# A change to a kernel

A Trainium2 kernel in raw Bass. Each change is traced through the code before it is run; then its result is given, and at the end why.

## The inputs

From the reference program:

~~~python
D_MODEL = 1024
BATCH = 1
SEQ = 512
DEPTH = 1
GRID_W = 64
HEAD_DIM = 64
N_HEADS_DIL = 8
N_HEADS_NA = 8
WIDTH_DIL = N_HEADS_DIL * HEAD_DIM
WIDTH_NA = N_HEADS_NA * HEAD_DIM
DIL_PATTERNS = ((128, 1), (512, 4), (2048, 16))
QUERY_BLOCK = 64
NA_ROWS_MAX = 8
NA_COLS = 16
T5_BUCKETS = 32
T5_MAX_DISTANCE = 1024
D_FF = 2816
CONV_WIDTH = 3
RMS_EPS = 1e-6
IN_SPLITS = (WIDTH_DIL, WIDTH_DIL, WIDTH_DIL, WIDTH_NA, WIDTH_NA, WIDTH_NA, D_MODEL, D_MODEL)
IN_COLS = sum(IN_SPLITS)
DEPTH_2 = 2
CTX_LEN = 256
N_BRANCH = 3
BRANCH_W = 1024
Q_BLOCK = 128
EPS = 1e-6
ROPE_BASE = 10000.0
NEG_INF = -1e30
MLA_HEADS = 8
MLA_NOPE = 64
MLA_ROPE = 32
MLA_V = 128
MLA_Q_RANK = 384
MLA_KV_RANK = 256
DIFF_HEADS = 8
DIFF_HD = 64
DIFF_V = 2 * DIFF_HD
SWA_HEADS = 16
SWA_KV_HEADS = 4
SWA_GROUP = SWA_HEADS // SWA_KV_HEADS
SWA_HD = 64
WINDOW = 128
D_IN = sum(IN_SPLITS_2)
_drawn_inputs = setup_inputs
def setup_inputs(seed=0):
    out = dict(first_inputs(seed))
    for name, value in second_inputs(seed + 1).items():
        if name != "x":
            out[name + "_2"] = value
    return out
def setup_inputs(seed=0):
    import zlib
    import numpy as np
    out = dict(_drawn_inputs(seed))
    spreads = {}
    factors = {'g_mix': 8.0,
     'g_ffn': 3.898,
     'conv_b': 8.0,
     'g_final': 2.714,
     'b_mod_2': 5.188,
     'norm_g_2': 5.635,
     'mla_q_norm_2': 8.0,
     'mla_kv_norm_2': 8.0,
     'diff_lq1_2': 2.911,
     'diff_lk1_2': 8.0,
     'diff_lk2_2': 6.283,
     'diff_subln_2': 8.0,
     'swa_sink_2': 8.0,
     'final_norm_2': 2.865}
    for name, (base, spread) in spreads.items():
        noise = np.random.default_rng([zlib.crc32(name.encode()), seed]).standard_normal(out[name].shape)
        drawn = base * np.exp(spread * noise) if base else spread * noise
        out[name] = __import__('jax').numpy.asarray(drawn.astype(out[name].dtype))
    for name, factor in factors.items():
        out[name] = (out[name] * factor).astype(out[name].dtype)
    return out
~~~

## The kernel

This version passes the check below. Parts that the changes do not touch are left out, as marked.

~~~python
import math
from contextlib import ExitStack
import numpy as np
import concourse.bass as bass
from concourse import mybir
F32 = mybir.dt.float32
F32R = mybir.dt.float32r
ACT = mybir.ActivationFunctionType
ALU = mybir.AluOpType
AXX = mybir.AxisListType.X
D = 1024
NK = D // 128
LAT = 512
CTX = 256
TOK = LAT + CTX
# ... lines 16 to 26 left out
def shape_constants():
# ... lines 28 to 45 left out
    row, col = np.repeat(np.arange(8), 64), np.tile(np.arange(64), 8)
# ... lines 47 to 70 left out
class Stage:
    def __init__(self, kind, **kw):
        self.kind = kind
        self.p = kw
        self.base = {}
    def __getitem__(self, key):
        return self.p.get(key)
    def at(self, base):
        self.base = dict(base)
        return self
def evacs(s):
    return s["chunks"] if s["name"] in TWIN else s["subs"] * s["chunks"] // 2
TWIN = ("dil", "na", "swa",)
BOTH_FIRST = ("dil", "na", "diff", "swa",)
SCALED_LAST = ("swa",)
def plan():
# ... lines 87 to 92 left out
    for l in range(2):
        cq = l == 0
# ... lines 95 to 101 left out
        st += [Stage("merge", name="merge", r=1, subs=1, ctx=cq, l=l)]
        st += [Stage("swapre", **com)]
        st += [Stage("units", name="swa", n=8, nh=2, nn=0, subs=1, items=2 * ni, chunks=nc, unroll=1, **com)]
        st += [Stage("merge", name="merge", r=2, subs=1, ctx=cq, l=l)]
        st += [Stage("out", name="layer", ctx=cq, l=l)]
    st += [Stage("norm", what="final", nk=8, size=D, ctx=False), Stage("store")]
    now = {}
# ... lines 109 to 115 stand in the diff
    now["y"] = 1
    for i, s in enumerate(st):
        s.base = dict(now)
# ... lines 119 to 131 stand in the diff
            n, subs = s["n"], s["subs"]
            add(s, h=n * s["nh"], n=n * s["nn"], scores=n * subs * s["items"], maxed=n * subs * s["items"],
                exped=n * subs * s["items"], normed=n * subs * (1 if s["name"] in SCALED_LAST else s["items"]), rl_mm=n * (s["name"] in SCALED_LAST), transposed=n * subs * s["chunks"] * (2 if s["name"] in TWIN else 1),
                pt_act=n * evacs(s), pt_dve=n * evacs(s), o_done=n * subs, y=n * subs)
            add(s, rope_in=n, qk_low=n, **({} if s["first"] else dict(qk_high=n)))
# ... lines 137 to 175 left out
def program(nc, w, out, scratch_t5, scratch_na, rows_t5, rows_na):
    stages, totals = plan()
    ctx = ExitStack()
    with ctx:
        def sb(name, shape, dt=F32):
            return ctx.enter_context(nc.sbuf_tensor(name, shape, dt))
        XT = sb("xT", [128, NK, LAT])
        HR = sb("h_high", [128, NK, TOK], F32R)
        HL = sb("h_low", [128, NK, TOK], F32R)
# ... lines 185 to 194 left out
        WR = sb("w_high", [128, 2, NK, 128], F32R)
        WL = sb("w_low", [128, 2, NK, 128], F32R)
# ... lines 197 to 203 left out
        BT = YM[:, 16 * TOK:16 * TOK + 2 * 896].rearrange("p (h c) -> p h c", h=2)
        VB = sb("v", [128, 6, 256])
        Z = YM[:, 12 * TOK:13 * TOK]
        PP = sb("probs", [128, 5120])
# ... lines 208 to 210 left out
        ones = sb("ones", [128, 128])
# ... lines 212 to 223 left out
        SK = sb("sink", [128, 2, 16])
        NSK = sb("neg_sink", [128, 2, 16])
        REL = sb("rel_bias_and_one", [33, 8])
# ... lines 227 to 233 stand in the diff
        MX = sb("row_max", [128, 16])
        PS = ctx.enter_context(nc.psum_tensor("ps", [128, 4096], F32))
        def bank(b, n=512, lo=0):
            return PS[:, 512 * b + lo:512 * b + lo + n]
        SQ = PP[:, 0:2 * TOK].rearrange("p (s t) -> p s t", s=2)
        RS = PP[:, 2 * TOK:3 * TOK]
        TU = PP[:, 3 * TOK:5 * TOK].rearrange("p (s t) -> p s t", s=2)
        P4 = PP[:, 0:4 * TOK].rearrange("p (q t) -> p q t", q=4)
        PC = PP[:, 4 * TOK:4 * TOK + 2 * CTX].rearrange("p (q t) -> p q t", q=2)
        EB = PP[:, 4 * TOK + 2 * CTX:4 * TOK + 2 * CTX + 2 * TOK].rearrange("p (s t) -> p s t", s=2)
# ... lines 244 to 256 left out
        def sem(name):
            return ctx.enter_context(nc.semaphore(name))
        S = {k: sem("s_" + k) for k in totals if k not in ("h", "n")}
# ... lines 260 to 263 left out
        s_h = sem("s_split_done")
# ... lines 265 to 294 left out
        def cnt(s, key, t, per, off):
            return t * per + (s.base[key] + off)
# ... lines 297 to 320 left out
        def sp_setup(sp, s):
            def rows(dst0, tile, src):
# ... lines 323 to 366 left out
        def sp_stage(sp, s):
# ... lines 368 to 392 left out
                    def body(t, u, i):
                        load_plain(sp, s, t, 2, u, [((0, 288, 3), wuq[l][:, :, bass.ds(i * 96, 96)]),
                                                    ((288, 384, 2), wukv[l][:, :, bass.ds(i * 192, 192)])])
                        load_split(sp, s, t, 2, u, cols(win2[l], i * 128 + C_Z))
                    repeat(sp, 8, 2, body)
                elif name == "diff":
                    def body(t, u, i):
                        for j, c in enumerate((C_DQ, C_DK, C_DV, C_Z + 1024)):
                            load_split(sp, s, t, 4, j, cols(win2[l], i * 128 + c))
                    repeat(sp, 8, 1, body)
                else:
                    def body(t, u, i):
                        load_split(sp, s, t, 2, 1, cols(win2[l], i * 128 + C_Z + 2048))
                        load_split(sp, s, t, 2, 2, cols(win2[l], i * 128 + (C_SQ + 128)))
# ... lines 407 to 411 left out
                    def body(t, u, i):
                        for j in range(2):
                            if not (isinstance(i, int) and i + j == 0):
                                load_split(sp, s, t, 4, 2 * j, cols(win1, i * 128 + (3072 + 1024 * j)))
                            load_split(sp, s, t, 4, 2 * j + 1, [((slice(2 * a, 2 * a + 2), slice(0, 128)), (wbd, wbn)[j][:, 2 * a:2 * a + 2, bass.ds(i * 128, 128)])
                                                                for a in (1, 0)])
# ... lines 418 to 421 left out
                    def body(t, u, i):
                        load_split(sp, s, t, 4, 2 * u, cols(win2[l], i * 128 + (C_GM + 1024 * s["r"])))
                        load_split(sp, s, t, 4, 2 * u + 1, cols(wb2[l][s["r"]], i * 128))
# ... lines 425 to 435 left out
            elif k == "down":
                for b in range(22):
                    hf, kb = b % 2, b // 2
# ... lines 439 to 449 left out
        def act_high(act, s, t, per, off, nk=NK):
            k = raw_slot(s, t, per, off)
            g = s.base["h"] + off + (t * per if isinstance(t, int) else 2)
            if s["h_end"] is not None and isinstance(t, int) and g >= s["h_end"]:
                return
            act.wait_ge(s_raw[k], half(s, "h", t, per, off) * 32 + 32)
            if g >= 2:
                act.wait_ge(s_h, cnt(s, "h", t, per, off - 1))
            act.activation(WR[:, k, 0:nk], WRAW[:, k, 0:nk], ACT.Copy).then_inc(s_high, 1)
        def dve_low(dve, s, t, per, off, nk=NK):
            k = raw_slot(s, t, per, off)
            g = s.base["h"] + off + (t * per if isinstance(t, int) else 2)
            if s["h_end"] is not None and isinstance(t, int) and g >= s["h_end"]:
                return
            dve.wait_ge(s_high, cnt(s, "h", t, per, off + 1))
            nc.vector.tensor_tensor(WL[:, k, 0:nk], WRAW[:, k, 0:nk], WR[:, k, 0:nk].bitcast(F32), ALU.subtract).then_inc(s_low, 1)
        def mm(*a, **kw):
            return nc.tensor.matmul(*a, **kw)
        def split_steps(pe, s, t, per, off, m, groups, high=HR, low=HL, k0=0, nk=NK, ready=None, since=0):
# ... lines 469 to 471 left out
            for lo, n, ps in groups:
                for kc in range(nk):
                    if ready is not None and lo == 0:
                        pe.wait_ge(S[ready], s.base[ready] - since + k0 + kc + 1)
                    trio = [(WR[:, k, kc, 0:m], high[:, k0 + kc, lo:lo + n]), (WR[:, k, kc, 0:m], low[:, k0 + kc, lo:lo + n]),
                            (WL[:, k, kc, 0:m], high[:, k0 + kc, lo:lo + n])]
                    for j, (a, b) in enumerate(trio):
                        last = mm(ps, a, b, start=kc == 0 and j == 0, stop=kc == nk - 1 and j == 2)
                    if kc < nk - 1 or lo != groups[-1][0]:
                        yield
            last.then_inc(s_h, 1)
            yield
# ... lines 484 to 513 stand in the diff
                next(steps, None)
        def mod_parts(dst, wt, c):
            for kc in range(NK):
                j = 32 * (kc % 4)
                last = mm(dst[j:j + 32, :], CS[:, c, kc, :], wt(kc), start=kc < 4, stop=kc >= 4, skip_group_check=True)
            return last
        def mod_total(pe, s, t, per, off, col):
            pe.wait_ge(S["mod_copy"], cnt(s, "mod_copy", t, per, off + 1))
            mm(col, MP[:, :], PICK[:, :], start=True, stop=True).then_inc(S["mod_sum"], 1)
        def mod_block(pe, s, t, per, off, c, b, at=0):
            kk = plain_slot(s, t, per, off)
            pe_wait_plain(pe, s, t, per, off)
            mod_parts(bank(b, 128, at), lambda kc: WN[:, kk, 128 * kc:128 * kc + 128], c).then_inc(s_n, 1)
        def act_mod(act, s, t, per, off, b, at=0):
            act.wait_ge(s_n, cnt(s, "n", t, per, off + 1))
            act.activation(MP[:, :], bank(b, 128, at), ACT.Copy).then_inc(S["mod_copy"], 1)
# ... lines 530 to 535 left out
        def tgroups(b, ctxq, m=128):
            g = [(0, LAT, PS[0:m, 512 * b:512 * b + 512])]
            if ctxq:
                g.append((LAT, CTX, PS[0:m, 512 * b + 512:512 * b + 768]))
            return g
# ... lines 541 to 544 left out
        def near(j, qt):
            at = 2304 * j + (0, 512, 1152, 1792)[qt]
            return PP[:, at:at + 640]
        def items_of(s, i, sub):
            name, cq = s["name"], s["cq"]
            res = []
            if s["first"]:
                for qt in range(4):
                    for j in range(2):
                        b0 = 384 - 128 * qt
                        bias = BT[:, j, b0:b0 + 512]
# ... lines 556 to 573 left out
            rows = {"mla": [slice(0, 96)], "diff": [slice(0, 64), slice(64, 128)]}[name]
# ... lines 575 to 661 left out
        def act_exps(act, s, t, u, i, sub, splits, after=lambda idx: None):
# ... lines 663 to 677 left out
        def dve_softmax(dve, s, t, u, i, sub, splits, after=lambda idx: None):
# ... lines 679 to 687 left out
                    v.tensor_tensor_reduce(out=it["dst"], in0=src, in1=it["bias"], scale=1.0, scalar=-3.0e38, op0=ALU.add, op1=ALU.max,
                                           accum_out=MX[:, idx:idx + 1])
                    v.drain()
                    v.tensor_scalar(NM[:, idx:idx + 1], MX[:, idx:idx + 1], -1.0, None, ALU.mult).then_inc(S["maxed"], 1)
# ... lines 692 to 697 left out
                    v.tensor_reduce(NM[:, idx:idx + 1], src, AXX, ALU.max, negate=True).then_inc(S["maxed"], 1)
# ... lines 699 to 711 left out
                    v.tensor_scalar(it["dst"], it["dst"], RL[:, one], None, ALU.mult).then_inc(S["normed"], 1)
# ... lines 713 to 836 left out
        def evac_twin(eng, s, t, u, i, j, after=lambda c: None):
            n, per = s["chunks"], s["unroll"]
            chs = chunks_of(s, i, 0)
            for c in range(n):
                eng.wait_ge(S["transposed"], cnt(s, "transposed", t, per * 2 * n, 2 * u * n + 2 * c + j + 1))
                src, dst = turned(s, c, j, 128 * len(chs[c][j][0]))
# ... lines 843 to 847 left out
        def evac_pt(eng, s, t, u, i, sub, which, after=None):
# ... lines 849 to 860 left out
        def evac_cols(s, b, dst, cq, rows=slice(0, 128)):
# ... lines 862 to 866 left out
        def qk_steps(pe, s, t, u, i, ahead):
# ... lines 868 to 872 left out
            if name == "mla":
# ... lines 874 to 876 left out
                for lo, n, ps in tgroups(0, cq, 96):
                    for kc in range(3):
                        last = mm(ps, WN[:, k, 96 * kc:96 * kc + 96], M[:, kc, lo:lo + n], start=kc == 0, stop=kc == 2)
                        if kc == 2 and (lo > 0 or not cq):
                            last.then_inc(S["q_mm"], 1)
                        yield
                if ahead:
                    pe.wait_ge(S["z_ev"], cnt(s, "z_ev", t, ui, u))
                else:
                    pe_latent_spread(pe, s, 1, s.base["lat_ri"] - 2)
                    pe.wait_ge(S["lat_n"], s.base["lat_n"])
                for lo, n, ps in tgroups(2, True, 64):
                    for kc in range(2):
                        last = mm(ps, WN[:, k, 288 + 192 * kc:288 + 192 * kc + 64], M[:, 3 + kc, lo:lo + n], start=kc == 0, stop=kc == 1)
                        if lo == 0 or kc == 0:
                            yield
                last.then_inc(S["kv_ev"], 1)
                yield
            elif name == "swa":
# ... lines 896 to 902 stand in the diff
                    pe.wait_ge(S["z_ev"], cnt(s, "z_ev", t, ui, u))
                if ahead and s["first"]:
                    pe.wait_ge(S["qk_low"], cnt(s, "qk_low", t, ui, u))
                yield from split_steps(pe, s, t, s["nh"], 1, 128, tgroups(2, not s["first"]))
        def side_plan(s):
# ... lines 908 to 911 left out
            at = min([g for g in range(s["items"] // size) if done_by(s, q + k + v, g) >= q] + [s["items"]])
# ... lines 913 to 916 left out
        def pe_rope(pe, s, t, u, name):
            ui = s["unroll"]
            rows = 96 if name == "mla" else 128
# ... lines 920 to 965 left out
                pe_split(pe, s, t, 2, u, 128, tgroups(2, s["cq"]))
            elif name == "diff":
                pe_split(pe, s, t, 4, 3, 128, tgroups(2, s["cq"]))
# ... lines 969 to 973 left out
        def act_proj_qk(act, s, t, u, i, first=False):
# ... lines 975 to 1004 left out
        def act_qk_high(act, s, t, u, i):
# ... lines 1006 to 1010 left out
            rows = slice(0, 96) if name == "mla" else slice(0, 128)
# ... lines 1012 to 1017 left out
        def dve_qk_low(dve, s, t, u, i):
# ... lines 1019 to 1027 left out
            rows = slice(0, 96) if name == "mla" else slice(0, 128)
# ... lines 1029 to 1041 left out
            v.tensor_tensor(x, x, tmp, ALU.add).then_inc(S["roped"], 1)
            v.drain()
        def dve_proj_qk(dve, s, t, u, i, first=False):
# ... lines 1045 to 1064 left out
        def act_proj_v(act, s, t, u, i, first=False):
# ... lines 1066 to 1075 left out
        def dve_proj_v(dve, s, t, u, i, first=False):
# ... lines 1077 to 1086 left out
            nc.vector.tensor_copy(VB[:, 0:nt, 0:128], PS[:, 0:128 * nt].rearrange("p (a d) -> p a d", d=128)).then_inc(S["v_ev"], 1)
# ... lines 1088 to 1208 left out
                yield from split_steps(pe, s, t, 2, 1, 128, tgroups(2, s["cq"]))
# ... lines 1210 to 1217 left out
                yield from split_steps(pe, s, t, 2, u, 128, tgroups(2, s["cq"]))
# ... lines 1219 to 1485 left out
        def norm_source(s, kc):
            what = s["what"]
            x = XT[:, kc, :]
            if what in ("gfinal", "final"):
                v = (V_GFIN if what == "gfinal" else V_FN) + kc
                return [(x, 0, LAT, VT[:, v:v + 1], None)]
            if what in ("h1", "h2"):
                a, sh = (0, 0) if what == "h1" else (1, 24)
                return [(x, 0, LAT, AC[:, a, kc:kc + 1], MOD[:, sh + kc, 0:1])]
            l = s["l"]
            b = 48 + 24 * l + kc
            return [(x, 0, LAT, AC[:, 2 + 2 * l, kc:kc + 1], MOD[:, b, 0:1]),
                    (CT[:, kc, :], LAT, CTX, AC[:, 3 + 2 * l, kc:kc + 1], MOD[:, b, 1:2])]
        def pe_rows(pe, s):
            pe.wait_ge(S["ctx_in"], s.base["ctx_in"] + 32)
            for j in range(4):
                for e in range(2):
                    for a in range(2):
# ... lines 1504 to 1511 stand in the diff
            c = w["ctx_2"][0].rearrange("(a p) d -> p a d", p=128)
            for a in range(2):
                act.dma_start(SQ_ROWS[:, a, :], c[:, a, :]).then_inc(S["ctx_in"], 16)
        def tiles_of(ctx):
            return 6 if ctx else 4
        def norm_bank(s):
# ... lines 1518 to 1528 stand in the diff
                last = mm(ps, rows[:, tt:tt + 1].to_broadcast([128, 128]), ident[:, :], start=True, stop=True, skip_group_check=True)
            return last
# ... lines 1531 to 1605 stand in the diff
        def latent_tiles(s, g):
            return tiles_of(g == 1 or s["cq"])
        LROWS = ((0, 1, 2), (3, 4))
        LSQ = PP[:, 0:5 * TOK].rearrange("p (a t) -> p a t", a=5)
        def pe_latent(pe, s, g):
            for kc in LROWS[g]:
                pe.wait_ge(S["lat_sq"], s.base["lat_sq"] + kc + 1)
# ... lines 1613 to 1615 left out
            last.then_inc(S["lat_ss"], 1)
        def pe_latent_spread(pe, s, g, base):
            pe.wait_ge(S["lat_ri"], base + g + 1)
            pe_spread(4 + 2 * g, LT2[:, g, :], g == 1 or s["cq"]).then_inc(S["lat_sp"], 1)
        def act_square(act, s, j):
            act.wait_ge(S["mm_ev"], s.base["mm_ev"] + 8 + j + 1)
            n = TOK if j >= 3 or s["cq"] else LAT
            act.activation(LSQ[:, j, 0:n], M[:, j, 0:n], ACT.Square).then_inc(S["lat_sq"], 1)
# ... lines 1624 to 1632 left out
        def dve_latent(dve, s, g):
            v = nc.vector
            dve.wait_ge(S["lat_sp"], s.base["lat_sp"] + g + 1)
            for kc in LROWS[g]:
                at = (V_QN + 3 * s["l"] + kc) if g == 0 else (V_KVN + 2 * s["l"] + kc - 3)
# ... lines 1638 to 1642 left out
        def pe_stage(pe, s):
# ... lines 1644 to 1678 left out
            elif k == "merge":
                subs = s["subs"]
                nk = 4 if subs == 2 else 8
                def body(t, u, i):
                    for j in range(subs):
                        off = u * subs + j
                        gb = j if subs == 2 else 0
                        if s.base["tanh"] + off > 0 or not isinstance(t, int):
                            pe.wait_ge(S["tanh"], cnt(s, "tanh", t, 2, off if subs == 2 else u))
                        pe_split(pe, s, t, 4, 2 * off, 128, tgroups(gb, s["ctx"]))
                        if s.base["merged"] + off > 0:
                            pe.wait_ge(S["merged"], cnt(s, "merged", t, 2, off))
                        pe_split(pe, s, t, 4, 2 * off + 1, 128, tgroups(2 + gb, s["ctx"]), high=YH, low=YL, k0=4 * gb, nk=nk,
                                 ready="y_high" if isinstance(i, int) and i == 0 else None)
# ... lines 1693 to 1695 left out
                with pe.Fori(1, 8 // (2 // subs)) as t:
                    for u in range(2 // subs):
                        body(t, u, t * (2 // subs) + u)
# ... lines 1699 to 1723 stand in the diff
                def body(t, u, i):
                    for j in range(2):
# ... lines 1726 to 1732 stand in the diff
                            mod_total(pe, s, t, 4, 2 * u + j - 1, PS[:, bass.ds(i * 4 + (7 * 512 + 2 * j - 2), 2)])
                        mod_block(pe, s, t, 4, 2 * u + j, 1, 6)
                body(0, 0, 0)
                body(0, 1, 1)
                with pe.Fori(1, NF // 2) as t:
# ... lines 1738 to 1740 left out
            elif k == "down":
                for b in range(22):
                    hf, kb = b % 2, b // 2
# ... lines 1744 to 1746 left out
                    for m in range(4):
                        for a in range(2):
                            trio = [(WR[:, k, 4 * a + m], f_high(kb)[:, a]), (WR[:, k, 4 * a + m], f_low(kb)[:, a]), (WL[:, k, 4 * a + m], f_high(kb)[:, a])]
                            for e, (x, y) in enumerate(trio):
                                last = mm(bank(4 * hf + m), x, y, start=kb == 0 and a == 0 and e == 0, stop=kb == 10 and a == 1 and e == 2,
# ... lines 1752 to 1758 stand in the diff
                    pe_split(pe, s, 0, 0, j, m, tgroups(2 * (j % 2), s["cq"] or j >= 3, m))
                    if j == 3:
                        pe_latent(pe, s, 0)
                    if j == 4:
                        pe_latent_spread(pe, s, 0, s.base["lat_ri"])
                pe.wait_ge(S["mm_ev"], s.base["mm_ev"] + 8 + 6)
                mm(bank(2)[0:96, :], TAB["rot_mla"][:, :], Q[0:96, 0:LAT], start=True, stop=True).then_inc(S["rope_mm"], 1)
                pe_latent(pe, s, 1)
            elif k == "swapre":
                for j in range(4):
                    if j >= 2:
                        pe.wait_ge(S["mm_ev"], s.base["mm_ev"] + 8 + j - 1)
                        pe.wait_ge(S["k_out"], s.base["k_out"] + j - 1)
                    pe_split(pe, s, 0, 0, j, 128, tgroups(2 * (j % 2), True))
                for g in range(4):
                    if g == 0:
                        pe.wait_ge(S["mm_ev"], s.base["mm_ev"] + 8 + 4)
                    mm(bank(4 + g), TAB["rot_hd"][:, :], KB[:, g, 0:LAT], start=True, stop=True).then_inc(S["rope_mm"], 1)
# ... lines 1777 to 1781 left out
            elif k == "store":
                for kc in range(8):
                    a, hf = kc // 2, kc % 2
# ... lines 1785 to 1789 left out
        def act_stage(act, s):
# ... lines 1791 to 1811 left out
            elif k == "merge":
# ... lines 1813 to 1816 left out
                def body(t, u, i):
                    for j in range(subs):
                        off = u * subs + j
                        act_high(act, s, t, 4, 2 * off + 1, 4 if subs == 2 else 8)
                        if isinstance(i, int) and i + j == 0:
                            for kc in range(NK):
                                act.wait_ge(S["y_low"], s.base["y_low"] + kc + 1)
                                act.activation(YH[:, kc, 0:nn], YT[kc % 4][:, 0:nn].bitcast(F32), ACT.Copy).then_inc(S["y_high"], 1)
                        act.wait_ge(s_h, cnt(s, "h", t, 4, 2 * off + 1))
                        if s.base["merged"] + off >= 2 or not isinstance(t, int):
                            act.wait_ge(S["merged"], cnt(s, "merged", t, 2, off - 1))
                        for d, p in evac_cols(s, j if subs == 2 else 0, SQ[:, off % 2, :], s["ctx"]):
                            last = act.activation(d, p, ACT.Tanh, scale=0.5)
                        last.then_inc(S["tanh"], 1)
                        act_high(act, s, t, 4, 2 * off + 2)
# ... lines 1832 to 1834 left out
                with act.Fori(1, 8 // (2 // subs)) as t:
                    for u in range(2 // subs):
                        body(t, u, t * (2 // subs) + u)
            elif k == "out":
# ... lines 1839 to 1854 stand in the diff
                with act.Fori(1, 3) as t:
                    for u in range(2):
                        body(t, u, t * 2 + u)
                for u in range(2):
# ... lines 1859 to 1864 stand in the diff
                    act.activation(f_high(kb), F[:, 2 * kb:2 * kb + 2, :], ACT.Copy).then_inc(S["f_high"], 1)
                f_split(0)
                act_high(act, s, 0, 0, 1)
# ... lines 1868 to 1873 left out
                def body(t, u, i):
                    act_high(act, s, t, 4, 2 * u + 2)
                    act_mod(act, s, t, 4, 2 * u, 6)
                    act_high(act, s, t, 4, 2 * u + 3)
                    act_mod(act, s, t, 4, 2 * u + 1, 6)
                    act.wait_ge(S["up_ev"], cnt(s, "up_ev", t, 4, 2 * u + 2))
                    G = PP[:, 1024 * u + 512:1024 * u + 1024]
                    act.activation(G, G, ACT.Gelu_apprx_tanh).then_inc(S["gelu"], 1)
# ... lines 1882 to 1906 left out
        def dve_stage(dve, s):
# ... lines 1908 to 1949 left out
                    v.tensor_copy(XT[:, kc, :], bank(4 + kc % 4)).then_inc(S["mm_ev"], 1)
# ... lines 1951 to 1999 left out
            elif k == "out":
                g0 = 16 if l is None else 64 + 24 * l
                nn = TOK if s["ctx"] else LAT
                for kc in range(NK):
                    dve.wait_ge(S["m_high"], s.base["m_high"] + kc + 1)
                    v.tensor_tensor(HL[:, kc, 0:nn], M[:, kc, 0:nn], HR[:, kc, 0:nn].bitcast(F32), ALU.subtract).then_inc(S["m_low"], 1)
                if s["ctx"]:
                    dve_rows(dve, s)
                    v.drain()
                def body(t, u, i):
                    dve_low(dve, s, t, 2, u + 1)
                    dve.wait_ge(s_h, cnt(s, "h", t, 2, u + 1))
                    for lo, n, ps in tgroups(2 * u, s["ctx"]):
                        c = 0 if lo == 0 else 1
                        big = XT if lo == 0 else CT
                        dst = big[:, bass.ds(i, 1), :].rearrange("p a t -> p (a t)")
# ... lines 2016 to 2026 stand in the diff
                    b = 1024 * (u % 2)
                    v.tensor_tensor(F[:, bass.ds(i, 1), :].rearrange("p a t -> p (a t)"), PP[:, b:b + 512], PP[:, b + 512:b + 1024], ALU.mult)
                    v.drain()
                def body(t, u, i):
                    for j in range(2):
                        dve_low(dve, s, t, 4, 2 * u + j + 2)
                        dve.wait_ge(s_h, cnt(s, "h", t, 4, 2 * u + j + 1))
                        b = 1024 * u + 512 * j
                        U, ps = PP[:, b:b + 512], bank(2 * u + j)
                        c = i + NF * j
                        cw = [VT[:, bass.ds(c + b, 1)] for b in (V_CW0, V_CW1, V_CW2, V_CB)]
                        v.tensor_scalar(U, ps, cw[1], cw[3], ALU.mult, ALU.add)
                        v.drain()
                        v.scalar_tensor_tensor(out=U[:, 1:512], in0=ps[:, 0:511], scalar=cw[0], in1=U[:, 1:512], op0=ALU.mult, op1=ALU.add)
                        v.drain()
                        v.scalar_tensor_tensor(out=U[:, 0:511], in0=ps[:, 1:512], scalar=cw[2], in1=U[:, 0:511], op0=ALU.mult, op1=ALU.add)\
                         .then_inc(S["up_ev"], 1)
                        if j == 0 and not (isinstance(i, int) and i == 0):
                            gated(t, u - 1, i - 1)
# ... lines 2046 to 2058 left out
            elif k == "down":
                def f_split(kb):
                    if kb >= 6:
                        dve.wait_ge(s_h, s.base["h"] + 2 * (kb - 6) + 2)
                    dve.wait_ge(S["f_high"], s.base["f_high"] + kb + 1)
                    v.tensor_tensor(f_low(kb), F[:, 2 * kb:2 * kb + 2, :], f_high(kb).bitcast(F32), ALU.subtract).then_inc(S["f_low"], 1)
                f_split(0)
                dve_low(dve, s, 0, 0, 1)
                for kb in range(11):
                    if kb < 10:
                        f_split(kb + 1)
                    for e in range(2):
                        dve_low(dve, s, 0, 0, 2 * kb + 2 + e)
                for hf in range(2):
                    dve.wait_ge(s_h, s.base["h"] + 21 + hf)
                    for m in range(4):
# ... lines 2075 to 2080 stand in the diff
                        dve_low(dve, s, 0, 0, j + 1)
                    dve.wait_ge(s_h, s.base["h"] + j + 1)
                    rows = slice(0, 96) if j == 5 else slice(0, 128)
                    dst = Q if j == 5 else M[:, j, :]
                    for d, p in evac_cols(s, 2 * (j % 2), dst, s["cq"] or j >= 3, rows):
                        last = v.tensor_copy(d, p)
                    last.then_inc(S["mm_ev"], 1)
# ... lines 2088 to 2091 left out
                v.drain()
                dve_rope(dve, s, 0, 0, 1, Q[0:96, 0:LAT], 96, 2, TAB["cos_mla"][:, :], TAB["sin_mla"][:, :])
                v.tensor_copy(KH[64:96, :], Q[64:96, :])
                v.drain()
# ... lines 2096 to 2108 left out
                        v.tensor_copy(PP[:, TOK * (j - 2):TOK * (j - 1)], PS[:, b:b + TOK]).then_inc(S["mm_ev"], 1)
# ... lines 2110 to 2116 left out
            elif k == "store":
                for kc in range(8):
                    a, hf = kc // 2, kc % 2
# ... lines 2120 to 2171 left out
def kernel(**inputs):
# ... lines 2173 to 2185 left out
    scratch_t5 = nc.dram_tensor("scratch_t5", (8, 128, 1024), _mybir.dt.float32).ap()
    scratch_na = nc.dram_tensor("scratch_na", (8, 64, 1920), _mybir.dt.float32).ap()
# ... lines 2188 to 2192 left out
~~~

## The check

Each version is built for the chip and then run in the instruction-level simulator with its race detector on. The run must end, and the outputs must be finite and agree with the reference within bounds. A version can fail by a data race, a semaphore race, a deadlock, NaN or inf, wrong values, a read of memory that it has not written, or a refusal by the build. The simulator fills memory that was never written with NaN and refuses most reads of bytes that still belong to an earlier tile.

## Change 1, to the kernel above

~~~diff
--- before.py
+++ after.py
@@ -109,7 +109,7 @@
     def add(s, **kw):
         for k, v in kw.items():
             now[k] = now.get(k, 0) + v
-    keys = ("h n square square_mm rstd scaled high low_row lat_sq lat_ss lat_rs lat_ri lat_sp lat_n rinv spread fin down_ev x_t mm_ev rope_in rope_mm roped q_mm k_mm k_out q_out kv_ev kv_low vt_in vt_mm v_ev z_ev tanh scores maxed exped normed "
+    keys = ("h n square added square_mm rstd scaled high low_row lat_sq lat_ss lat_rs lat_ri lat_sp lat_n rinv spread fin down_ev x_t mm_ev rope_in rope_mm roped q_mm k_mm k_out q_out kv_ev kv_low vt_in vt_mm v_ev z_ev tanh scores maxed exped normed "
             "pt_act pt_dve rl_mm transposed o_done o_sq o_ss o_rs y bias merged up_ev gelu f_high f_low y_low y_high m_high m_low out_ev ctx_in mod_copy mod_sum qk_high qk_low").split()
     for k in keys:
         now[k] = 0
@@ -119,13 +119,14 @@
         s.index = i
         k = s.kind
         if k == "norm":
-            add(s, square=s["nk"], square_mm=s["nk"], rstd=1, rinv=1, spread=1)
+            add(s, square=s["nk"], added=s["nk"] - 1, square_mm=1, rstd=1, rinv=1, spread=1)
             if s["what"] == "gfinal":
                 add(s, fin=8)
             if s["rows"]:
                 add(s, ctx_in=32, x_t=4)
             if s["what"] in ("h1", "h2", "layer"):
-                add(s, scaled=8, high=8, low_row=8)
+                m = 16 if s["ctx"] else 8
+                add(s, scaled=m, high=m, low_row=m)
         elif k == "mod":
             add(s, mod_copy=4, mod_sum=4)
         elif k == "units":
@@ -227,7 +228,7 @@
         EPSB = sb("eps", [128, 1])
         NM = sb("neg_max", [128, 16])
         SL = sb("exp_sum", [128, 16])
-        RT = sb("rstd_rows", [128, 6])
+        RT = sb("rstd_rows", [128, 8])
         LT2 = sb("latent_rstd_rows", [128, 2, 6])
         SE = sb("sink_exp", [128, 16])
         RL = sb("exp_sum_inv", [128, 16])
@@ -484,30 +485,36 @@
         def pe_split(*a, **kw):
             for _ in split_steps(*a, **kw):
                 pass
-        def pe_rows_two(pe, s, per, pairs, ready):
+        def pe_rows_two(pe, s, pairs, rows):
             base = s.base["h"]
             k = [base % 2, (base + 1) % 2]
             lag = 0 if len(pairs[0]) > 1 else 3
-            assert per is not None
             def trio(j, kc, lo, n, ps):
                 both = [(WR[:, k[j], kc, :], HR[:, kc, lo:lo + n]), (WR[:, k[j], kc, :], HL[:, kc, lo:lo + n]), (WL[:, k[j], kc, :], HR[:, kc, lo:lo + n])]
                 for e, (a, b) in enumerate(both):
                     last = mm(ps, a, b, start=kc == 0 and e == 0, stop=kc == NK - 1 and e == 2, skip_group_check=True)
                 return last
+            def row(o):
+                pe.wait_ge(S["low_row"], s.base["low_row"] - rows + o + 1)
             pe.wait_ge(s_low, base + 2)
             for kc in range(NK):
-                pe.wait_ge(S[ready], s.base[ready] - 8 + kc + 1)
-                for lo, n, ps in pairs[0]:
-                    last = trio(0, kc, lo, n, ps)
-                if kc == NK - 1:
+                row(kc)
+                last = trio(0, kc, *pairs[0][0])
+                if kc == NK - 1 and len(pairs[0]) == 1:
                     last.then_inc(s_h, 1)
                 if kc >= lag:
                     last = trio(1, kc - lag, *pairs[1][0])
             for kc in range(NK - lag, NK):
                 last = trio(1, kc, *pairs[1][0])
-            for lo, n, ps in pairs[1][1:]:
+            if len(pairs[0]) > 1:
                 for kc in range(NK):
-                    last = trio(1, kc, lo, n, ps)
+                    row(8 + kc)
+                    last = trio(0, kc, *pairs[0][1])
+                last.then_inc(s_h, 1)
+                for kc in range(NK):
+                    last = trio(1, kc, *pairs[1][1])
+            elif rows == 16:
+                row(15)
             last.then_inc(s_h, 1)
         def few(steps, n):
             for _ in range(n):
@@ -896,7 +903,7 @@
                 yield from split_steps(pe, s, t, 2, 0, 128, tgroups(0, cq))
             else:
                 if s["name"] == "dil" and not ahead:
-                    pe_rows_two(pe, s, 3, (tgroups(0, False), tgroups(2, False)), "low_row")
+                    pe_rows_two(pe, s, (tgroups(0, False), tgroups(2, False)), 8)
                     return
                 yield from split_steps(pe, s, t, s["nh"], 0, 128, tgroups(0, cq))
                 if ahead and name == "diff":
@@ -1504,8 +1511,8 @@
                         kc = 2 * j + e
                         last = nc.tensor.transpose(bank(4 + j, 128, 256 * e + 128 * a), SQ_ROWS[:, a, 128 * kc:128 * kc + 128], ident[:, :])
                 last.then_inc(S["x_t"], 1)
-        def dve_rows(dve, s):
-            for j in range(4):
+        def dve_rows(dve, s, part=range(4)):
+            for j in part:
                 dve.wait_ge(S["x_t"], s.base["x_t"] + 8 + j + 1)
                 nc.vector.tensor_copy(CT[:, 2 * j:2 * j + 2, :], bank(4 + j).rearrange("p (e t) -> p e t", e=2))
         def act_rows(act):
@@ -1518,11 +1525,15 @@
             return 6 if s["what"] in ("h2", "final") or s["l"] == 1 else 0
         def done_in_out(s):
             return norm_bank(s) == 6
-        def pe_sums(b, kc, ctx):
-            for tt in range(tiles_of(ctx)):
-                last = mm(bank(b, 2, 2 * tt), SQ[:, kc % 2, 128 * tt:128 * tt + 128], ones[:, 0:2], start=kc + tt == 0, stop=kc == NK - 1,
-                          skip_group_check=True)
-            last.then_inc(S["square_mm"], 1)
+        def squares(kc, lo, n):
+            return RS[:, lo:lo + n] if kc == 0 else SQ[:, kc % 2, lo:lo + n]
+        def dve_add(dve, s, kc, ctx):
+            dve.wait_ge(S["square"], s.base["square"] + kc + 1)
+            n = TOK if ctx else LAT
+            nc.vector.tensor_tensor(RS[:, 0:n], RS[:, 0:n], squares(kc, 0, n), ALU.add).then_inc(S["added"], 1)
+            nc.vector.drain()
+        def warm_root(act):
+            act.activation(RT[:, 6:7], EPSB[:, :], ACT.Sqrt)
         def pe_spread(dst, rows, ctx):
             for tt in range(tiles_of(ctx)):
                 ps = bank(dst, 128, 128 * tt) if tt < 4 else bank(dst + 1, 128, 128 * (tt - 4))
@@ -1531,75 +1542,87 @@
         def pe_norm(pe, s):
             if s["rows"]:
                 pe_rows(pe, s)
-            for kc in range(6 if done_in_out(s) else 0, NK):
-                pe.wait_ge(S["square"], s.base["square"] + kc + 1)
-                pe_sums(norm_bank(s), kc, s["ctx"])
+            pe.wait_ge(S["added"], s.base["added"] + NK - 1)
+            for tt in range(tiles_of(s["ctx"])):
+                last = mm(bank(norm_bank(s), 2, 2 * tt), RS[:, 128 * tt:128 * tt + 128], ones[:, 0:2], start=True, stop=True, skip_group_check=True)
+            last.then_inc(S["square_mm"], 1)
             pe.wait_ge(S["rinv"], s.base["rinv"] + 1)
             pe_spread(4, RT, s["ctx"]).then_inc(S["spread"], 1)
         def act_row(act, s, kc):
             for x, lo, n, a, b in norm_source(s, kc):
-                last = act.activation(SQ[:, kc % 2, lo:lo + n], x, ACT.Square)
+                last = act.activation(squares(kc, lo, n), x, ACT.Square)
             last.then_inc(S["square"], 1)
         def act_norm(act, s):
             nk = s["nk"]
+            if s["what"] == "h1":
+                warm_root(act)
             if s["what"] in ("h1", "h2", "layer"):
-                act_high(act, Stage("first", h_end=None).at(s.base), 0, 0, 0)
+                for j in range(2 if s["what"] == "layer" and s["l"] == 0 else 1):
+                    act_high(act, Stage("first", h_end=None).at(s.base), 0, 0, j)
             for kc in range(7 if done_in_out(s) else 0, nk):
-                if s.base["square_mm"] + kc > 1:
-                    act.wait_ge(S["square_mm"], s.base["square_mm"] + kc - 1)
+                if kc >= 3:
+                    act.wait_ge(S["added"], s.base["added"] + kc - 2)
                 if s["what"] == "gfinal":
                     act.wait_ge(S["down_ev"], s.base["down_ev"] - 8 + kc + 1)
                 if s["what"] == "layer" and s["l"] == 0:
                     act.wait_ge(S["fin"], s.base["fin"] - 8 + kc + 1)
                 act_row(act, s, kc)
-                if kc == (7 if done_in_out(s) else 3) and s["what"] in ("h2", "layer"):
+                if kc == 7 and done_in_out(s) and s["what"] != "final":
                     act_high(act, Stage("first", h_end=None).at(s.base), 0, 0, 1)
-            act.wait_ge(S["square_mm"], s.base["square_mm"] + nk)
+            act.wait_ge(S["square_mm"], s.base["square_mm"] + 1)
             nt = tiles_of(s["ctx"])
             sums = bank(norm_bank(s), 2 * nt).rearrange("p (a e) -> p a e", e=2)
             act.activation(RT[:, 0:nt], sums[:, :, 0], ACT.Sqrt, scale=1.0 / s["size"], bias=EPSB[:, :]).then_inc(S["rstd"], 1)
             if s["what"] == "h1":
                 act_high(act, Stage("first", h_end=None).at(s.base), 0, 0, 1)
             if s["what"] in ("h1", "h2", "layer"):
-                for kc in range(nk):
-                    act.wait_ge(S["scaled"], s.base["scaled"] + kc + 1)
-                    for x, lo, n, a, b in norm_source(s, kc):
-                        last = act.activation(HR[:, kc, lo:lo + n], TU[:, kc % 2, lo:lo + n], ACT.Identity, bias=b)
-                    last.then_inc(S["high"], 1)
+                for o in range(16 if s["ctx"] else 8):
+                    kc = o % 8
+                    x, lo, n, a, b = norm_source(s, kc)[o // 8]
+                    act.wait_ge(S["scaled"], s.base["scaled"] + o + 1)
+                    act.activation(HR[:, kc, lo:lo + n], TU[:, kc % 2, lo:lo + n], ACT.Identity, bias=b).then_inc(S["high"], 1)
         def dve_norm(dve, s):
             v = nc.vector
             split = s["what"] in ("h1", "h2", "layer")
+            if s["what"] == "layer" and s["l"] == 0:
+                for j in range(2):
+                    dve_low(dve, Stage("first", h_end=None).at(s.base), 0, 0, j)
+            for kc in range(6 if done_in_out(s) else 4 if s["rows"] else 1, NK):
+                dve_add(dve, s, kc, s["ctx"])
             if s["rows"]:
-                dve_rows(dve, s)
-            if s["what"] in ("h2", "layer"):
+                dve_rows(dve, s, (0, 1))
+            if s["what"] == "h2" or s["l"] == 1:
                 for j in range(2):
                     dve_low(dve, Stage("first", h_end=None).at(s.base), 0, 0, j)
             dve.wait_ge(S["rstd"], s.base["rstd"] + 1)
             nt = tiles_of(s["ctx"])
             v.reciprocal(RT[:, 0:nt], RT[:, 0:nt]).then_inc(S["rinv"], 1)
+            if s["rows"]:
+                dve_rows(dve, s, (2, 3))
             if s["what"] == "h1":
                 for j in range(2):
                     dve_low(dve, Stage("first", h_end=None).at(s.base), 0, 0, j)
             dve.wait_ge(S["spread"], s.base["spread"] + 1)
-            def low(kc):
-                dve.wait_ge(S["high"], s.base["high"] + kc + 1)
-                for x, lo, n, a, b in norm_source(s, kc):
-                    last = v.scalar_tensor_tensor(out=HL[:, kc, lo:lo + n], in0=TU[:, kc % 2, lo:lo + n], scalar=b,
-                                           in1=HR[:, kc, lo:lo + n].bitcast(F32), op0=ALU.add, op1=ALU.subtract)
-                last.then_inc(S["low_row"], 1)
+            def low(o):
+                kc = o % 8
+                x, lo, n, a, b = norm_source(s, kc)[o // 8]
+                dve.wait_ge(S["high"], s.base["high"] + o + 1)
+                v.scalar_tensor_tensor(out=HL[:, kc, lo:lo + n], in0=TU[:, kc % 2, lo:lo + n], scalar=b,
+                                       in1=HR[:, kc, lo:lo + n].bitcast(F32), op0=ALU.add, op1=ALU.subtract).then_inc(S["low_row"], 1)
                 v.drain()
-            for kc in range(s["nk"]):
-                for x, lo, n, a, b in norm_source(s, kc):
-                    dst = TU[:, kc % 2, lo:lo + n] if split else x
-                    last = v.scalar_tensor_tensor(out=dst, in0=x, scalar=a, in1=bank(4 if lo == 0 else 5, n), op0=ALU.mult, op1=ALU.mult)
+            for o in range(16 if s["ctx"] else 8):
+                kc = o % 8
+                x, lo, n, a, b = norm_source(s, kc)[o // 8]
+                dst = TU[:, kc % 2, lo:lo + n] if split else x
+                last = v.scalar_tensor_tensor(out=dst, in0=x, scalar=a, in1=bank(4 if lo == 0 else 5, n), op0=ALU.mult, op1=ALU.mult)
                 if s["what"] == "gfinal":
                     last.then_inc(S["fin"], 1)
                 if split:
                     last.then_inc(S["scaled"], 1)
-                    if kc:
-                        low(kc - 1)
+                    if o:
+                        low(o - 1)
             if split:
-                low(s["nk"] - 1)
+                low(15 if s["ctx"] else 7)
         def latent_parts(s, g, kc):
             both = g == 1 or s["cq"]
             return [(0, LAT, bank(4 + 2 * g))] + ([(LAT, CTX, bank(5 + 2 * g, CTX))] if both else [])
@@ -1699,25 +1722,13 @@
             elif k == "out":
                 if s["ctx"]:
                     pe_rows(pe, s)
-                def out_sums(u, t):
-                    for tt in range(tiles_of(s["ctx"])):
-                        last = mm(bank(6, 2, 2 * tt), SQ[:, u, 128 * tt:128 * tt + 128], ones[:, 0:2], start=False, stop=False,
-                                  skip_group_check=True)
-                    last.then_inc(S["square_mm"], 1)
                 def body(t, u, i):
                     if s.base["out_ev"] + u - 1 > 0 or not isinstance(t, int):
                         pe.wait_ge(S["out_ev"], cnt(s, "out_ev", t, 2, u - 1))
                     pe_split(pe, s, t, 2, u, 128, tgroups(2 * u, s["ctx"]), ready="m_low" if isinstance(i, int) and i == 0 else None)
-                    if not isinstance(t, int):
-                        pe.wait_ge(S["square"], cnt(s, "square", t, 2, u - 1))
-                        out_sums(u, t)
                 for u in range(2):
                     body(0, u, u)
-                for u in range(2):
-                    body(1, u, 2 + u)
-                    pe.wait_ge(S["square"], s.base["square"] + u + 1)
-                    pe_sums(6, u, s["ctx"])
-                with pe.Fori(2, 4) as t:
+                with pe.Fori(1, 4) as t:
                     for u in range(2):
                         body(t, u, t * 2 + u)
             elif k == "up":
@@ -1726,7 +1737,7 @@
                         if not (isinstance(i, int) and i < 2):
                             pe.wait_ge(S["up_ev"], cnt(s, "up_ev", t, 4, 2 * u + j - 3))
                         if isinstance(i, int) and i + j == 0:
-                            pe_rows_two(pe, s, 4, (tgroups(0, False), tgroups(1, False)), "low_row")
+                            pe_rows_two(pe, s, (tgroups(0, False), tgroups(1, False)), 8)
                         elif not (isinstance(i, int) and i == 0):
                             pe_split(pe, s, t, 4, 2 * u + j, 128, tgroups(2 * u + j, False))
                         if not (isinstance(i, int) and i + j == 0):
@@ -1752,7 +1763,7 @@
                                           skip_group_check=True)
                     last.then_inc(s_h, 1)
             elif k == "pre":
-                pe_rows_two(pe, s, 0, (tgroups(0, s["cq"]), tgroups(2, s["cq"])), "low_row")
+                pe_rows_two(pe, s, (tgroups(0, s["cq"]), tgroups(2, s["cq"])), 16)
                 for j in range(2, 6):
                     pe.wait_ge(S["mm_ev"], s.base["mm_ev"] + 8 + j - 1)
                     m = 96 if j == 5 else 128
@@ -1839,16 +1850,18 @@
                 nn = TOK if s["ctx"] else LAT
                 for kc in range(NK):
                     act.activation(HR[:, kc, 0:nn], M[:, kc, 0:nn], ACT.Copy).then_inc(S["m_high"], 1)
+                warm_root(act)
                 def body(t, u, i):
                     act_high(act, s, t, 2, u + 1)
                     if isinstance(i, int) and i == 0:
                         return
                     act.wait_ge(S["out_ev"], cnt(s, "out_ev", t, 2, u))
-                    if not isinstance(t, int) or 2 * t + u > 2:
-                        act.wait_ge(S["square_mm"], cnt(s, "square_mm", t, 2, u - 2))
+                    if not isinstance(t, int) or t == 3:
+                        act.wait_ge(S["added"], cnt(s, "added", t, 2, u - 3))
                     for big, lo, n in [(XT, 0, LAT)] + ([(CT, LAT, CTX)] if s["ctx"] else []):
                         src = big[:, i - 1, :] if isinstance(i, int) else big[:, bass.ds(i - 1, 1), :].rearrange("p a t -> p (a t)")
-                        last = act.activation(SQ[:, 1 - u, lo:lo + n], src, ACT.Square)
+                        dst = squares(0, lo, n) if isinstance(i, int) and i == 1 else SQ[:, 1 - u, lo:lo + n]
+                        last = act.activation(dst, src, ACT.Square)
                     last.then_inc(S["square"], 1)
                 for u in range(2):
                     body(0, u, u)
@@ -1859,6 +1872,7 @@
                     body(3, u, 6 + u)
             elif k == "down":
                 act_rows(act)
+                warm_root(act)
                 def f_split(kb):
                     if kb >= 6:
                         act.wait_ge(s_h, s.base["h"] + 2 * (kb - 6) + 2)
@@ -2016,11 +2030,10 @@
                         gate = MOD[:, bass.ds(i + g0, 1), c]
                         last = v.scalar_tensor_tensor(out=dst, in0=ps, scalar=gate, in1=dst, op0=ALU.mult, op1=ALU.add)
                     last.then_inc(S["out_ev"], 1)
-                with dve.Fori(0, 3) as t:
-                    for u in range(2):
-                        body(t, u, t * 2 + u)
-                for u in range(2):
-                    body(3, u, 6 + u)
+                    if i >= 3:
+                        dve_add(dve, s, i - 2, s["ctx"])
+                for i in range(8):
+                    body(i // 2, i % 2, i)
             elif k == "up":
                 def gated(t, u, i):
                     dve.wait_ge(S["gelu"], cnt(s, "gelu", t, 2, u + 1))
@@ -2075,6 +2088,10 @@
                         kc = 4 * hf + m
                         v.scalar_tensor_tensor(out=XT[:, kc, :], in0=bank(kc), scalar=MOD[:, 40 + kc, 0:1], in1=XT[:, kc, :],
                                                op0=ALU.mult, op1=ALU.add).then_inc(S["down_ev"], 1)
+                    if hf == 0:
+                        v.drain()
+                        for kc in range(1, 4):
+                            dve_add(dve, s, kc, False)
             elif k == "pre":
                 for j in range(6):
                     if j:
~~~

### Trace

1. The hunks in order.
- Plan: new key `added`, `nk - 1` per norm. `square_mm` drops from `nk` to 1. `scaled`, `high` and `low_row` are 16 with ctx, else 8.
- `RT` grows from 6 to 8 columns.
- `pe_rows_two`: new signature, waits `low_row` per row, and runs the context columns (rows 8 to 15) second.
- The dil caller passes 8, up 8, pre 16.
- `dve_rows` gains `part`.
- `squares` puts row 0 in `RS` (PP 1536:2304) and later rows in `SQ[kc % 2]`. `dve_add` sums into `RS`. `warm_root` writes `RT[:, 6:7]`.
- `pe_norm` does one set of matmuls from `RS`.
- `act_norm` and `dve_norm` are reordered, with 8 or 16 half-rows.
- PE out loses its sums. ACT out waits `added`. DVE out is unrolled with adds. DVE down gains adds 1 to 3 between its halves.

2. Count of `added`. For h1, `range(1, NK)` gives 7. For h2, final and layer 1, DVE out runs `if i >= 3: dve_add(dve, s, i - 2, ...)`, so i=3..7 gives rows 1..5. `dve_norm` then starts at 6 and gives 6 and 7, total 7. The out stage adds nothing to `square` or `added`, so both stages hold one base. For gfinal, down gives 1, 2, 3 and the rows branch starts at 4, total 7. Which norm carries `rows` is in lines left out. Layer 0's ACT reads `CT` after only a `fin` wait, so `rows` fits gfinal. Under that reading `wait_ge(S["added"], base + NK - 1)` is met exactly.

3. Slot reuse in `SQ`. In `act_norm`, row 3 overwrites `SQ[1]`, last read by add 1, and waits `added` base+1. Row 7 waits base+5, the add that read `SQ[1]` for row 5. In ACT out, trip i squares row i-1: i=1 goes to `RS`, i=2 to `SQ[1]`, i=3 to `SQ[0]`, agreeing with `kc % 2`. Its wait `cnt(s, "added", t, 2, u - 3)` is base+i-3: i=4 waits 1 (row 3 over row 1), i=7 waits 4 (row 6 over row 4). Row 7 follows in `act_norm` at 5. Each wait names the last reader.

4. Does DVE out wait in a cycle? At i=3 DVE has raised `out_ev` to 4, then waits `square` base+2, row 1. ACT squares row 1 at i=2 after `out_ev` base+2, already given. At i=7 add 5 wants square 6, from ACT i=6, which needs `out_ev` 6 and `added` 3. Add 3 ran at i=5. No cycle. ACT's `act_high` at each trip waits on loads and `s_h`, and PE needs `out_ev` one trip behind, as before.

5. Does down wait in a cycle? After half 0, DVE waits `square` base+2 to base+4, produced by gfinal's ACT. ACT must first finish down; its conversions need `s_h` from matmuls whose DVE halves were issued before the evacuation. Row 0 to 3 squares need `down_ev` base-8+1..4 on the gfinal base, all raised in half 0. Row 3 also needs `added` 1, which is add 1, ahead of it on DVE. Row 4 waits `down_ev` 5, from half 1 afterwards. It runs through.

6. `RS` as accumulator: is each in-place read ordered? `dve_add` ends in `nc.vector.drain()`; the Trainium skill's VectorE page says the ordinary pipeline flush does not make a same-engine read-after-write safe, and here an explicit drain sits between adds. Row 0's write by ACT is covered by `square` >= base+2, since ACT is strict FIFO. PE reads after `added` 7. The next ACT write of `RS` follows the `square_mm` wait in the same `act_norm`.

7. Other tenants of PP 1536:2304. The up stage uses 0:2048; DVE reaches it after `rstd`, hence after PE read `RS`. In gfinal n is 512, so only 1536:2048 is written, after `down_ev`, later on DVE than the gated products. `LSQ` is written by ACT after `mm_ev`, behind the same chain. `SQ_ROWS` is defined in a line left out. In out its transposes precede the matmuls that lead to `out_ev` 1, so the row 0 write is later anyway; in gfinal a clash would need it to begin under 2048.

8. The removed `square_mm` waits and PSUM. Old sums accumulated with `start=kc + tt == 0`; now each 2-column output is one matmul with `start=True`. PSUM's rule is that `first_mm` clears bits, not data, so earlier columns survive. Bank 0 in gfinal is read by down's evacuation before add 4 on DVE, so PE's write is after it. Bank 6 in h2 follows `dve_rows` on DVE.

9. Split `dve_rows` in gfinal. Banks 4 and 5 are copied before `reciprocal(...).then_inc(S["rinv"])`; PE's spread, four tiles, writes bank 4 only after `rinv`. Banks 6 and 7 are copied before any `fin`, so layer 0's ACT sees a complete `CT`.

10. Half-rows. With ctx, o=7 uses `TU` slot 1 and o=8 slot 0, columns 512:768. DVE issues scale o, then `low(o - 1)`, which waits `high` and drains; scale o+1 reuses the slot of o-1 after it. In `pe_rows_two` for pre with cq, rows 0..7 feed columns 0:512, rows 8..15 the context; the first `s_h` comes after both groups of pair 0, the second after pair 1, two in all. Without cq, lag is 3: trio(1, 0..4) inside, 5..7 after, then `row(15)` before the second increment, which orders later context reads. Base minus 16 agrees with the plan if layer norms have ctx, which `norm_source`'s two sources for both layers bear out.

11. Weight halves. For layer 0, ACT converts j=0 and 1 first, and DVE subtracts both first: matched. For h2 and layer 1, j=0 comes first and j=1 after row 7; DVE subtracts after adds 6 and 7, which need only rows already squared. h1 is unchanged.

12. `warm_root` reads `EPSB` earlier than before. In h1 it now precedes the squares; who fills `EPSB`, and the wait on it, are in lines left out. Column 6 is outside `RT[:, 0:nt]`, nt at most 6, so DVE and PE never touch it. Row 7's wait on `out_ev` is not printed either, and the old `square_mm` wait did not supply it.

13. Weighing: no printed line yields a fault. The riskiest new access is the in-place `RS` sum shared by ACT, DVE and PE, closed by the `added` wait of base+7 and the drain in `dve_add`. The residue is the early `EPSB` read and the place of `SQ_ROWS`. The forecast is a pass.

Verdict before the run: it passes the check (chance of passing: 75 in 100).

### Result

The version passed the check. It also gave the right result on a Trainium2 chip.

## Why change 1 passed

A near version deadlocked:

~~~text
DeadlockException: Deadlock detected!
simulate(): machine quiescent with 42 timeline(s) still parked — deadlock:
  core 0 I-15316: parked on SemWait { wait: SyncWait { sync_type: semaphore, id: 101, ant_name: Some("s_added"), wait_mode: sem_ge_imm, wait_value: Some(22), wait_reg: None }, receive_overhead_ns: 4 }
  core 0 I-19379: parked on SemWait { wait: SyncWait { sync_type: semaphore, id: 166, ant_name: Some("s_whigh"), wait_mode: sem_ge_imm, wait_value: Some(132), wait_reg: None }, receive_overhead_ns: 7 }
[cut]
~~~

From that version to this one:

~~~diff
--- before.py
+++ after.py
@@ -1558,5 +1558,6 @@
                 warm_root(act)
             if s["what"] in ("h1", "h2", "layer"):
-                act_high(act, Stage("first", h_end=None).at(s.base), 0, 0, 0)
+                for j in range(2 if s["what"] == "layer" and s["l"] == 0 else 1):
+                    act_high(act, Stage("first", h_end=None).at(s.base), 0, 0, j)
             for kc in range(7 if done_in_out(s) else 0, nk):
                 if kc >= 3:
@@ -1567,5 +1568,5 @@
                     act.wait_ge(S["fin"], s.base["fin"] - 8 + kc + 1)
                 act_row(act, s, kc)
-                if kc == (7 if done_in_out(s) else 3) and s["what"] in ("h2", "layer"):
+                if kc == 7 and done_in_out(s) and s["what"] != "final":
                     act_high(act, Stage("first", h_end=None).at(s.base), 0, 0, 1)
             act.wait_ge(S["square_mm"], s.base["square_mm"] + 1)
~~~

The place that could most easily have broken is layer 0's norm. There DVE runs both `dve_low` calls before its first `dve_add`, and the second waits for `s_high` from ACT's conversion of weight half 1. This version converts both halves before any square, through `for j in range(2 if s["what"] == "layer" and s["l"] == 0 else 1)`.

The near version converted half 1 only after row 3 (`kc == (7 if done_in_out(s) else 3)`). Row 3 must first pass `act.wait_ge(S["added"], s.base["added"] + kc - 2)`, which needs one add. DVE could not reach that add, because its `dve_low` for j=1 came first.

The message fits. h1, h2 and gfinal contribute 7 adds each, 21 in all, so row 3 of layer 0 waits for 22, the value on `s_added`. The wait of 132 on `s_whigh` is likely DVE's second `dve_low`; the message names no engine.

The kernel before the change also converted half 1 after row 3. Its slot waits were on `square_mm`, raised by PE, and its `fin` waits are met by DVE in gfinal's norm, a stage earlier, so DVE was not in the loop. The rule comes from the code: two in-order instruction streams must not each place the other's needed increment behind their own wait.

The trace in hindsight. Step 11 decided it: "ACT converts j=0 and 1 first, and DVE subtracts both first: matched". It names the right lines but not row 3's wait for `added` base+1, which makes that order necessary.

Step 12 is right that no `out_ev` wait for row 7 is printed, but it leaves the ordering open. Row 7 waits `added` base+5. DVE issues add 5 in trip 7, after the write of row 7, so a printed wait orders it.

Step 8's "Bank 6 in h2 follows `dve_rows`" is a guess: the out stage calls it only if `s["ctx"]`, not printed for that stage. Step 10's "`row(15)` before the second increment" holds for the source lines only: `last.then_inc(s_h, 1)` attaches to a matmul already issued, so on PE the wait comes after it. Later context reads on PE still follow that wait. Steps 2, 7, 10 and 12 also lean on left-out lines. The pass settles the `EPSB` and `SQ_ROWS` doubts for this run.

To carry over. When a reduction moves from PE to DVE, list DVE's waits ahead of its first new increment, and check that whatever ACT has to raise for each of them comes before ACT itself waits for that increment.
